# A change to a kernel

A Trainium2 kernel in raw Bass. Each change is traced through the code before it is run; then its result is given, and at the end why.

## The inputs

From the reference program:

~~~python
D_MODEL = 1024
BATCH = 1
SEQ = 256
DEPTH = 2
GRID_W = 64
HEAD_DIM = 128
ATTN_WIDTH = D_MODEL
N_HEADS = ATTN_WIDTH // HEAD_DIM
N_KV_HEADS = 2
GROUP = N_HEADS // N_KV_HEADS
KV_WIDTH = N_KV_HEADS * HEAD_DIM
Q_BLOCK = 128
ROPE_THETA = 10000.0
ROPE_HALF = HEAD_DIM // 2
POOL_WINDOWS = (2, 4, 8, 16)
N_POOL_GROUPS = 4
POOL_WIDTH = D_MODEL // 2
POOL_GROUP_DIM = POOL_WIDTH // N_POOL_GROUPS
IN_COLS = ATTN_WIDTH + 2 * KV_WIDTH + POOL_WIDTH + 2 * D_MODEL
N_PEER_HEADS = 8
PEER_QUERY_DIM = 512
SUBKEY_DIM = PEER_QUERY_DIM // 2
N_KEYS = 128
N_EXPERTS = N_KEYS * N_KEYS
PEER_TOPK = 16
TOKEN_BLOCK = 128
N_ADA = 6
EPS = 1e-6
DEPTH_2 = 4
N_MIXERS = 3
HEAD_DIM_2 = 64
ROT_DIM = HEAD_DIM_2 // 4
ROPE_THETA_2 = 500000.0
NORM_EPS = 1e-6
D_FF = 4 * D_MODEL
DIFF_HEADS = D_MODEL // (2 * HEAD_DIM_2)
DIFF_QK_WIDTH = DIFF_HEADS * 2 * HEAD_DIM_2
DIFF_V_DIM = 2 * HEAD_DIM_2
DIFF_IN = 2 * DIFF_QK_WIDTH + DIFF_HEADS * DIFF_V_DIM
DENSE_Q_BLOCK = 128
MOBA_TOPK = 3
def setup_inputs(seed=0):
    out = dict(first_inputs(seed))
    for name, value in second_inputs(seed + 1).items():
        if name != "x":
            out[name + "_2"] = value
    return out
def setup_inputs(seed=0):
    import zlib
    import numpy as np
    out = dict(_drawn_inputs(seed))
    spreads = {}
    factors = {'q_norm_w': 8.0,
     'k_norm_w': 8.0,
     'pool_scale': 2.972,
     'mlp_norm_g_2': 3.204,
     'diff_lam_q2_2': 4.059,
     'diff_subln_g_2': 3.852,
     'swa_b_in_2': 25.668,
     'swa_sinks_2': 18.377,
     'final_norm_g_2': 7.86}
    for name, (base, spread) in spreads.items():
        noise = np.random.default_rng([zlib.crc32(name.encode()), seed]).standard_normal(out[name].shape)
        drawn = base * np.exp(spread * noise) if base else spread * noise
        out[name] = __import__('jax').numpy.asarray(drawn.astype(out[name].dtype))
    for name, factor in factors.items():
        out[name] = (out[name] * factor).astype(out[name].dtype)
    return out
~~~

## The kernel

This version passes the check below. Parts that the changes do not touch are left out, as marked.

~~~python
from contextlib import ExitStack
import concourse.bass as bass
import numpy as np
from concourse import mybir
F32 = mybir.dt.float32
F32R = mybir.dt.float32r
I32 = mybir.dt.int32
U32 = mybir.dt.uint32
ALU = mybir.AluOpType
ACT = mybir.ActivationFunctionType
AX = mybir.AxisListType.X
P = 128
D = 1024
S = 256
NT = S // P
KC = D // P
UC = 512
RING = 4
RING2 = 2
NPC = 4
DEPTH = 2
# ... lines 22 to 31 left out
NSET = 4
# ... lines 33 to 42 left out
SWA_UNITS = [(D, 256), (0, UC), (UC, 256), (UC + 256, 256)]
# ... lines 44 to 47 left out
COFF = {}
CW = 0
for _n, _w in CONSTS:
    COFF[_n] = (CW, CW + _w)
    CW += _w
CRES = COFF["m8"][0]
def const_table():
    t = np.zeros((P, CW), np.float32)
    def put(name, a):
        lo, hi = COFF[name]
# ... lines 58 to 71 left out
    for w in POOL_WINDOWS:
        lo = np.clip(tok - w // 2, 0, S)
# ... lines 74 to 105 left out
DIFF = Mixer(16, 2, 128, 2048, 2, 1, 16, 0.125, "causal")
# ... lines 107 to 113 left out
    def __init__(self, ring=RING):
        self.ring = ring
# ... lines 116 to 118 left out
        self.norm = 0
        self.xn = 0
# ... lines 121 to 135 left out
NMIX = 4
DENSE_AT = {2: 1, 3: 2, 4: 3}
SOON_AT = {1: 1, 2: 2, 3: 3}
SWA_HIGH_AT = {13: 0, 15: 1, 16: 2, 17: 3}
SPREAD_AT = {3: 1, 6: 2, 9: 3}
# ... lines 141 to 147 stand in the diff
NCH = len(CHUNKS)
ROWS_TAKEN = [1 + sum(CHUNKS[i][1] != CHUNKS[i - 1][1] for i in range(1, c + 1)) for c in range(NCH)]
ASKED = {1: 2, 2: 3, 4: 4, 6: 5, 8: 6, 10: 7}
SUM_AT = {u: q for q, u in enumerate(SUMS)}
def unit_table():
    at, n = {}, [0] * RING
    for u, slot in FIRST_UNITS + LATER_UNITS:
        n[slot] += 1
        at[u] = (slot, 16 * n[slot])
    return at
UNIT_AT = unit_table()
FIRST_ADA = [("ada", n) for n in range(4, 10)]
INS1 = ["x", "c", "ada_w", "ada_b", "norm_mix_w", "w_in", "q_norm_w", "k_norm_w", "w_attn_o",
        "pool_mix_w", "pool_scale", "w_pool_o", "w_out", "norm_ffn_w", "w_query", "sub_keys",
# ... lines 162 to 166 left out
def program(nc, T, out):
    with ExitStack() as ctx:
        def sb(name, shape, dt=F32):
            return ctx.enter_context(nc.sbuf_tensor(name, shape, dt))
        def sem(name):
            return ctx.enter_context(nc.semaphore(name))
        ctx.enter_context(nc.allow_non_contiguous_dma(reason="small parameter vectors"))
        const = sb("const", [P, CRES])
        def cst(name):
            lo, hi = COFF[name]
            return const[:, lo:hi]
        ident = cst("ident")
        x = sb("x_res", [P, NT, D])
        xn = sb("xn", [P, NT, D])
# ... lines 181 to 187 left out
        ring = sb("ring", [P, RING, KC, UC])
# ... lines 189 to 191 left out
        prow = sb("prow", [P, P])
        pcol = sb("pcol", [P, P])
        modc = sb("modc", [P, 48])
        cact = sb("cact", [P, KC])
        aff = sb("aff", [P, 4, KC])
        wrow = sb("wrow", [P, 4, P])
        st = sb("st", [P, 64])
        sm = sb("sm", [P, 2, NT, S])
        pr = sb("pr", [P, 2, NT, S])
        pT = sb("pT", [P, 2, NT, S])
        rope_t = sb("rope_t", [P, 4, 256])
# ... lines 203 to 225 left out
        psS = ctx.enter_context(nc.psum_tensor("psS", [P, 2, 512], F32))
# ... lines 227 to 277 left out
        def idx_at(cb):
            return psS[:, 0, 32 * (cb % 2):32 * (cb % 2) + TOPK]
        def w_at(cb):
            return psS[:, 0, 32 * (cb % 2) + 16:32 * (cb % 2) + 32]
        mixw = sm[:, 0, :, :].rearrange("p t s -> p (t s)").rearrange("p (g n) -> p g n", g=NPG)
# ... lines 283 to 290 stand in the diff
        def split_tensor(name, shape, at):
            return nc.alloc_sbuf_tensor_at(name, shape, F32R, offset=at)
# ... lines 293 to 301 left out
        def xT_full(g):
            buf = (pr, pT)[g // 2][:, :, :, :].rearrange("p a b s -> p (a b) s")
            return buf[:, 2 * (g % 2):2 * (g % 2) + 2, :]
        def square_scrap(i):
            if i < 8:
                return xn[:, 1, i * P:(i + 1) * P]
# ... lines 308 to 314 left out
        def part(p, which, kind, w):
# ... lines 316 to 321 stand in the diff
        pre_acc = sem("first_mix_partial_sums_ready")
        pre_sum = sem("first_mix_sums_done")
        late_ld = [sem(f"late_unit_quarter_loaded{i}") for i in range(6)]
        late_read = sem("late_unit_quarter_read")
        mix_acc_ready = sem("next_mix_partial_sums_ready")
        mix_done = sem("next_mix_sum_done")
# ... lines 328 to 330 left out
        s_pool = sem("pool_windows_loaded_again")
        s_masks = sem("masks_loaded")
        s_par = sem("params_loaded")
# ... lines 334 to 379 left out
        v_ld = [sem(f"v_set_landed{i}") for i in range(NSET)]
# ... lines 381 to 385 left out
        last_sum = sem("last_expert_sum_done")
# ... lines 387 to 391 left out
        it_used = sem("indices_by_pair_copied")
# ... lines 393 to 395 left out
        xr_ready = sem("token_rows_in_psum")
# ... lines 397 to 401 left out
        hi_ready = sem("piece_high_ready")
# ... lines 403 to 416 left out
        dchain = sem("dve_step")
# ... lines 418 to 420 left out
        arrive = sem("layer_arrived")
        go = sem("layer_go")
        waits_met = sem("waits_met")
        cleared = [ld, sk_ld, late_ld, q_ld, [late_read, mix_acc_ready, mix_done, gates_read, q0_ld, s_par, s_wide, s_poolw, x_ready, n_sq, n_rec, n_rstd,
# ... lines 425 to 432 left out
        def wait_loop(eng, s, value, alone=False):
            eng.wait_ge(s, value)
            if alone and not isinstance(value, int):
                eng.sem_inc(waits_met, 1)
        def layer_end(eng, l):
            eng.sem_inc(arrive, 1)
            eng.wait_ge(go, l + 1)
            eng.sem_inc(waits_met, 1)
        block = ctx.enter_context(nc.Block())
        @block.sync
        def _(sp):
# ... lines 444 to 450 left out
                             .rearrange("p (k n) -> p k n", k=KC), src).then_inc(ld[slot], 16)
# ... lines 452 to 466 stand in the diff
            sp.dma_start(rows2[32:64, :], T["mlp_norm_g_2"].rearrange("l (r j) -> (l r) j", j=P)).then_inc(s_rows, 16)
# ... lines 468 to 478 stand in the diff
                    unit(("ada", n), cols_of(T["ada_w"][l], n * UC, UC), *free)
# ... lines 480 to 483 left out
                if l:
                    sp.wait_ge(last_sum, l)
# ... lines 486 to 489 left out
                w_in(1, pre_acc, 2)
# ... lines 491 to 493 left out
                for g in range(2):
                    lo = (3 * g + 2) * D
                    sp.dma_start(rowb[:, g, :], T["ada_b"][l][lo:lo + D].rearrange("(a d) -> a d", a=1).to_broadcast([P, D])).then_inc(s_wide, 16)
                w_in(2, *split(0))
# ... lines 498 to 503 stand in the diff
                w_in(6, *split(4))
# ... lines 505 to 514 left out
                def keys_load(h):
                    sp.dma_start((pr if h < 2 else skn)[:, h % 2, :, :], T["sub_keys"][l][h].rearrange("q n d -> n q d")).then_inc(sk_ld[h % 2], 16)
                def late_quarters(*quarters):
                    for j in quarters if l + 1 < DEPTH else [j for j in quarters if j < 8]:
                        if LATE_BEFORE[j] is not None:
                            sp.wait_ge(late_read, LATE_BEFORE[j] + 1)
                        n, k = j // 4, 2 * (j % 4)
                        src = cols_of(T["ada_w"][l], (10 + n) * UC, UC) if n < 2 else cols_of(T["ada_w"][l + 1], (n - 2) * UC, UC)
                        sp.dma_start(late_at[LATE_BUF[j]], src[:, k:k + 2, :]).then_inc(late_ld[LATE_BUF[j]], 16)
                sp.wait_ge(tr_used, 4 + 5)
                late_quarters(0, 1)
                sp.wait_ge(pv_done, GQA.nout)
                late_quarters(2, 3, 4, 5)
                keys_load(0)
# ... lines 529 to 541 stand in the diff
                query_load(2)
                sp.wait_ge(lin_done, 8 + 11)
                keys_load(2)
                for h in range(3, PH):
                    sp.wait_ge(q_done, 2 * h - 2)
                    query_load(h)
                    if h > 3:
# ... lines 549 to 568 stand in the diff
                slot = i // 3
                if m is DIFF:
# ... lines 571 to 583 left out
                for n, (lo, cols) in enumerate(units):
# ... lines 585 to 588 left out
                    if i == 0 and n == 1:
                        sp.wait_ge(x_done, 2 * DEPTH + 2)
# ... lines 591 to 599 left out
                with sp.Fori(0, 3) as r:
                    for k, src in enumerate((down[2 * r], up[2 * r + 2], down[2 * r + 1], up[2 * r + 3])):
                        wait_loop(sp, lo_ready, 16 * r + NPC * (u0 + k - RING2 + 1))
                        at = (u0 + k) % RING2
                        dst = ring[:, at, :, :].rearrange("p k n -> p (k n)")
                        sp.dma_start(dst.rearrange("p (k n) -> p k n", k=KC if k % 2 else 4), src).then_inc(ld[at], 16)
# ... lines 606 to 610 left out
            sp.dma_start(out[0].rearrange("(t p) d -> p t d", p=P), xn[:, :, :]).then_inc(s_out, 16)
            sp.wait_ge(s_out, 16)
        @block.tensor
        def _(pe):
            def tr_group(C, srcs):
                if C.tr >= 2:
                    pe.wait_ge(tr_used, C.tr - 1)
                for n, src in enumerate(srcs):
# ... lines 619 to 632 stand in the diff
                    pe.wait_ge(lin_used, C.lin - 1)
# ... lines 634 to 639 left out
            def linear_by_k(C, lhs, kc, rhs, at):
# ... lines 641 to 643 left out
                for k in range(kc):
                    at(k)
# ... lines 646 to 695 left out
            def attention(C, m, v_piece=None, late=None, v_at=DENSE_AT, early=None):
# ... lines 697 to 699 left out
                for i in range(m.nsub + 4):
# ... lines 701 to 704 left out
                    if i < m.nsub:
                        g = C.sc + i
                        qb, kb, lo, hi = m.score_operands(i)
# ... lines 708 to 748 left out
            def mix_sum(n, first=False):
                acc = ada_acc[:, n % 2, :] if first else mix_acc[n]
                pe.wait_ge(pre_acc if first else mix_acc_ready, n + 1)
                for j in range(4):
# ... lines 753 to 768 stand in the diff
                acc = ada_acc[:, q % 2, :]
                row = {4: psS[:, 1, :], 5: psT[:, 1, :], 10: psS[:, 1, :], 11: psS[:, 1, :]}
                if n in row:
                    mm = pe.matmul(row[n], ones, acc, start=True, stop=True)
                else:
                    for j in range(4):
                        mm = pe.matmul(psS[:, 0, 4 * n + j:4 * n + j + 1], acc[:, j * P:(j + 1) * P], ones[:, 0:1],
# ... lines 776 to 782 stand in the diff
                C = Counts()
# ... lines 784 to 790 stand in the diff
                            ada_sum(3 + n)
                        if p == 3 and n == 7:
                            ada_sum(8)
                    return at
                for n in range(8):
# ... lines 796 to 803 stand in the diff
                                lo = COFF["pool"][0] + (g * NT + kt) * S
                                mm = pe.matmul(psT[:, g // 2, (g % 2) * S:(g % 2 + 1) * S],
                                               proj[:, kt, 1536 + g * P:1536 + (g + 1) * P], const[:, lo:lo + S],
# ... lines 807 to 827 left out
                later = l + 1 < DEPTH
# ... lines 829 to 846 left out
                def normed_rows(t, bank):
                    C.xn += 1
                    pe.wait_ge(xn_ready, C.xn)
# ... lines 850 to 914 left out
                def indices_by_pair(c):
                    pe.wait_ge(ri_ready, c + 1)
                    if c == 1:
                        pe.wait_ge(it_used, 1)
                    pe.matmul(idx_at(c), rep_i[:, c % 2, :], cst("g16"), start=True, stop=True,
                              skip_group_check=True).then_inc(it_done, 1)
                def weights_by_pair(c):
                    pe.wait_ge(rw_ready, c + 1)
                    if c + 1 < NCH:
                        pe.wait_ge(it_used, c + 2)
                    pe.matmul(w_at(c), rep_w, cst("g16"), start=True, stop=True, skip_group_check=True).then_inc(wt_done, 1)
                def expert_sum(c):
                    t = CHUNKS[c][1]
                    last = c >= NCH - NT
                    pe.wait_ge(wst_ready, c + 1)
# ... lines 930 to 935 stand in the diff
                                mm = pe.matmul(lin[32 * b:32 * b + 32, 2 * half + t, :], wst[:, c % 2, 4 * b + s, :],
                                               vrow(SETROWS * s + b)[:, half * 512:(half + 1) * 512], start=False, stop=last and s == NSET - 1,
                                               skip_group_check=True)
                        if c < NCH - 1:
                            mm.then_inc(v_free, 1)
                        elif s == NSET - 1:
                            mm.then_inc(last_sum, 1)
# ... lines 943 to 1003 left out
                tile_query(0, 0)
                pe.wait_ge(lin_used, lin0 + 6)
                rows_back(0)
                tile_scores(0, 0)
# ... lines 1008 to 1014 stand in the diff
                pe.wait_ge(tr_used, C.tr)
# ... lines 1016 to 1025 left out
                    merged_group(1, g, lin[:, g, :])
                pe.wait_ge(q_ld[0], 16)
# ... lines 1028 to 1033 stand in the diff
                half_linear(2, 1, xT, KC, out_columns(0), merged_copied)
                half_linear(3, 1, xT, KC, out_columns(1))
# ... lines 1036 to 1038 left out
                C.norm += 1
# ... lines 1040 to 1049 left out
                for b in range(4):
                    mm = pe.matmul(lin[:, b, :], ident, cst("zero"), start=True, stop=False, skip_group_check=True)
# ... lines 1052 to 1056 left out
                for c in range(1, NCH):
                    weights_by_pair(c)
# ... lines 1059 to 1065 stand in the diff
            pe.transpose(psT[:, 0, 0:80], rows2[0:80, :], ident[0:80, 0:80]).then_inc(p_tr, 1)
            pe.wait_ge(p_col, 1)
            def row_groups(C, first, used=None):
# ... lines 1069 to 1072 left out
                for k in range(2 * first, 2 * first + 4, 2):
                    tr_group(C, [x[:, t, (k + b) * P:(k + b + 1) * P] for b in range(2) for t in range(NT)])
            def linear2(cols, tr0=None, between=None):
                for p in range(NPC):
# ... lines 1077 to 1079 left out
                    if between is not None:
# ... lines 1081 to 1228 left out
        def _(act):
            chain = [0]
            def link(ins):
                chain[0] += 1
                ins.then_inc(achain, 1)
                act.wait_ge(achain, chain[0])
            def norm(C, layer=None):
# ... lines 1236 to 1242 stand in the diff
                        act.wait_ge(n_sq, 2 * n + 1)
                    elif n:
                        act.wait_ge(n_rstd, n)
                    if layer is not None:
                        wait_loop(act, x_done, 2 * layer + (t + 1), alone=True)
                    act.activation(tokb[:, 0, :], x[:, t, :], ACT.Square, accum_out=st[:, t:t + 1]).then_inc(n_sq, 1)
                act.wait_ge(n_rec, n + 1)
                act.activation(st[:, 4:6], st[:, 2:4], ACT.Sqrt).then_inc(n_rstd, 1)
                C.norm += 1
                C.xn += 2
# ... lines 1253 to 1289 left out
            act.activation(cact[:, :], cact[:, :], ACT.Silu).then_inc(s_cact, 1)
            act.wait_ge(s_const, 32)
            for l in range(DEPTH):
                C = Counts()
                chain[0] = 0
                norm(C, l)
# ... lines 1296 to 1301 stand in the diff
                    if n:
# ... lines 1303 to 1310 left out
                for n in range(8):
# ... lines 1312 to 1314 left out
                    if n == 3:
                        act.wait_ge(hn_sq, 1)
                        act.activation(st[:, 44:64], st[:, 24:44], ACT.Sqrt).then_inc(hn_rs, 1)
# ... lines 1318 to 1334 left out
                    if n == 5:
                        act.wait_ge(pl_mm, 2)
                        act.wait_ge(p_col, 1)
                        for g in range(NPG):
# ... lines 1339 to 1345 stand in the diff
                    act.wait_ge(*rec)
                    act.activation(st[:, 4 + t:5 + t], st[:, 2 + t:3 + t], ACT.Sqrt).then_inc(rstd, 1)
                def keys_copy(h):
                    act.wait_ge(sk_done, h + 1)
                    act.activation(skT[h % 2].rearrange("p a k -> p (a k)"), psS[:, 1, :], ACT.Copy).then_inc(sk_used, 1)
                def tile_query_copy(h, t):
                    act.wait_ge(q_done, 1 + CHUNKS.index((h, t)))
                    act.activation(qTx[:, :, t * P:(t + 1) * P], psS[:, 1, :].rearrange("p (b n) -> p b n", b=4), ACT.Copy).then_inc(q_used, 1)
                def query_copies(h):
                    keys_copy(h)
                    for half in range(2):
                        act.wait_ge(q_done, 2 * h + half + 1)
                        lo = 2 - 2 * half
                        act.activation(qTx[:, lo:lo + 2, :].rearrange("p a s -> p (a s)"), psS[:, 1, :], ACT.Copy).then_inc(q_used, 1)
                def token_rows(t):
                    act.activation(x_row, tokb[:, t, :], ACT.Copy).then_inc(xr_ready, 1)
# ... lines 1362 to 1403 left out
            norm(C, DEPTH)
            C.x = 1
            def row_squares(C):
                act.wait_ge(x_ready, C.x)
                n = C.norm
# ... lines 1409 to 1412 left out
                C.norm += 1
            def row_rstd(C, i):
                act.wait_ge(n_rec, C.norm)
                act.activation(st[:, 4:6], st[:, 2:4], ACT.Sqrt).then_inc(n_rstd, 1)
                act.wait_ge(n_rstd, i + 2)
            def high_at(slot, landed, q0, kind, w, first=False, pieces=range(NPC)):
# ... lines 1419 to 1424 stand in the diff
                    if not first:
                        wait_loop(act, pc_used, q0 + (p + 1 - NPC))
                    act.activation(part(p, 0, kind, w), raw_piece(slot, p, kind, w), ACT.Copy).then_inc(hi_ready, 1)
            def high(kind="flat", w=D):
                q0 = NPC * C.unit
                slot, landed = C.next_slot()
                high_at(slot, landed, q0, kind, w, first=(q0 == 0))
            def high_with_xT(C, gains, kind="flat", w=D):
                q0 = NPC * C.unit
                slot, landed = C.next_slot()
                high_at(slot, landed, q0, kind, w, first=(q0 == 0), pieces=range(0, 2))
                xT_high(C, gains, 0, 4)
                high_at(slot, landed, q0, kind, w, first=(q0 == 0), pieces=range(2, NPC))
# ... lines 1438 to 1450 left out
            for i, m in enumerate(MIXERS2):
# ... lines 1452 to 1475 left out
                def head_rstd(h0, done):
                    act.wait_ge(hn_sq, done)
                    act.activation(st[:, 44:60].rearrange("p (t h) -> p t h", t=NT)[:, :, h0:h0 + 4],
                                   st[:, 24:40].rearrange("p (t h) -> p t h", t=NT)[:, :, h0:h0 + 4], ACT.Sqrt).then_inc(hn_rs, 1)
                def beside(i):
# ... lines 1481 to 1485 left out
                    if m is not MOBA:
                        at = O_HIGH_AT if m is DIFF else SWA_HIGH_AT
# ... lines 1488 to 1503 left out
                def relu(n, b):
# ... lines 1505 to 1507 left out
                    act.activation(rl(b), (psS, psT)[b][:, :, :].rearrange("p b n -> p (b n)"), ACT.Relu).then_inc(rl_done, 1)
# ... lines 1509 to 1541 left out
        def _(dve):
            chain = [0]
            def link(ins):
                chain[0] += 1
                ins.then_inc(dchain, 1)
                dve.wait_ge(dchain, chain[0])
# ... lines 1548 to 1550 left out
            def restart_chain():
                dve.sem_clear(dchain)
                chain[0] = 0
            def norm(C, gain_row=None):
                n = C.norm
                dve.wait_ge(n_sq, 2 * n + 2)
                link(dve.tensor_scalar(st[:, 2:4], st[:, 0:2], 1.0 / D, EPS, ALU.mult, ALU.add))
                link(dve.reciprocal(st[:, 2:4], st[:, 2:4]))
                dve.sem_inc(n_rec, 1)
                dve.wait_ge(n_rstd, n + 1)
                for t in range(NT):
                    if gain_row is None:
                        dve.tensor_scalar(xn[:, t, :], x[:, t, :], st[:, 4 + t:5 + t], None, ALU.mult).then_inc(xn_ready, 1)
                    else:
                        to = gain_row[1]
                        link(dve.scalar_tensor_tensor(out=to[:, t, :], in0=x[:, t, :], scalar=st[:, 4 + t:5 + t], in1=gain_row[0],
                                                      op0=ALU.mult, op1=ALU.mult))
                C.norm += 1
                C.xn += 2
            def row_stats(C):
                dve.wait_ge(n_sq, 2 * C.norm + 2)
# ... lines 1572 to 1587 left out
            def tr_all(C, scale=None, shift=None):
                for k in range(0, KC, 2):
                    tr_copy(C, lambda b: xT[:, k + b, :],
                            None if scale is None else (lambda b: scale[:, k + b:k + b + 1]),
                            None if shift is None else (lambda b: shift[:, k + b:k + b + 1]))
# ... lines 1593 to 1727 left out
            def first_low(n, p):
                slot = UNIT_AT["in", n][0] if n else 0
                dve.wait_ge(hi_ready, NPC * n + p + 1)
                dve.tensor_tensor(part(p, 1, "flat", D), raw_unit(slot)[:, p * D:(p + 1) * D], part(p, 0, "flat", D).bitcast(F32),
                                  ALU.subtract).then_inc(lo_ready, 1)
# ... lines 1733 to 1765 left out
            def late_quarters(lo, hi, last):
                for j in range(lo, min(hi, last)):
                    n = j // 4
                    q = SUM_AT["ada", 10 + n] if n < 2 else None
                    acc = mix_acc[n - 2] if q is None else ada_acc[:, q % 2, :]
                    dve.wait_ge(late_ld[LATE_BUF[j]], LATE_LANDED[j])
                    if j % 4 == 0 and q is not None:
                        dve.wait_ge(s_ada, q - 1)
                    if j == 16:
                        dve.wait_ge(sk_done, 1)
                    for b in range(2):
                        k, w = 2 * (j % 4) + b, late_at[LATE_BUF[j]][:, b, :]
                        if k == 0:
                            ins = dve.tensor_scalar(acc, w, cact[:, 0:1], None, ALU.mult)
                        else:
                            ins = dve.scalar_tensor_tensor(out=acc, in0=w, scalar=cact[:, k:k + 1], in1=acc, op0=ALU.mult, op1=ALU.add)
                        link(ins)
                    dve.sem_inc(late_read, 1)
                    if j % 4 == 3:
                        dve.sem_inc(acc_ready if n < 2 else mix_acc_ready, 1)
            def mod_columns(a, w):
                lo = 24 * a
                if a:
                    dve.wait_ge(s_ada, SUM_AT["ada", 9] + 1)
                sums = psS[:, 0, lo:lo + 16] if a else mix_sums[:, :]
                link(dve.tensor_tensor(modc[:, lo:lo + 16], sums, pcol[:, lo:lo + 16], ALU.add))
                link(dve.tensor_scalar(aff[:, a, :], modc[:, lo + 8:lo + 16], 1.0, None, ALU.add))
                link(dve.tensor_tensor(aff[:, a, :], aff[:, a, :], pcol[:, w:w + 8], ALU.mult))
# ... lines 1794 to 1798 left out
            dve.memset(one_col, 1.0).then_inc(pchain, 1)
# ... lines 1800 to 1813 stand in the diff
                dve.wait_ge(p_tr, 1)
# ... lines 1815 to 1823 stand in the diff
                first_low(0, 1)
                first_xT(C, 2)
                first_xT_low(1)
                first_low(0, 2)
# ... lines 1828 to 1830 left out
                def lows(n, p0):
                    first_low(n, p0)
                    if p0 == 0:
                        first_low(n, 1)
# ... lines 1835 to 1841 left out
                link(dve.tensor_scalar(r, r, 1.0 / P, EPS, ALU.mult, ALU.add))
# ... lines 1843 to 1848 stand in the diff
                lows(5, 0)
# ... lines 1850 to 1858 left out
                def rotate(t, r):
# ... lines 1860 to 1862 left out
                    co = cst("cos")[:, t * 64 + r * 32:t * 64 + (r + 1) * 32].rearrange("p (a f) -> p a f", a=1).to_broadcast([P, nh, 32])
# ... lines 1864 to 1894 left out
                later = l + 1 < DEPTH
                late = QUARTERS if later else 8
# ... lines 1897 to 1919 left out
                def residual_row(t, u):
# ... lines 1921 to 1923 left out
                    dve.tensor_tensor(x[:, t, cols], x[:, t, cols], xn[:, 1 - t, cols], ALU.add).then_inc(lin_used, 1)
# ... lines 1925 to 1928 left out
                def norm_row(t):
# ... lines 1930 to 1934 left out
                    dve.tensor_scalar(xn[:, 1 - t, :], x[:, t, :], st[:, 4 + t:5 + t], None, ALU.mult).then_inc(xn_ready, 1)
# ... lines 1936 to 1985 left out
                def topk_part(c, part):
# ... lines 1987 to 2019 left out
                        link(dve.tensor_tensor(m(2 + q), down(posfl[:, q, :]), along(cst("iota")), ALU.is_equal))
# ... lines 2021 to 2034 left out
                def take_indices(c):
                    dve.wait_ge(it_done, c + 1)
                    dve.tensor_copy(eidxT[:, c % 4, :], idx_at(c)).then_inc(it_used, 1)
                def dots(c, after=None):
# ... lines 2039 to 2041 left out
                    dve.wait_ge(xr_ready, ROWS_TAKEN[c])
# ... lines 2043 to 2058 left out
                    if c + 1 < NCH:
# ... lines 2060 to 2062 left out
                def stationaries(c):
# ... lines 2064 to 2067 left out
                    dve.tensor_tensor(wst[:, c % 2, :, :].rearrange("p (b s) n -> p b s n", b=4),
                                      cst("m32").rearrange("p (a s n) -> p a s n", a=1, s=4).to_broadcast(grid),
                                      w_at(c).rearrange("p (b s n) -> p b s n", b=4, s=4).to_broadcast(grid),
                                      ALU.mult).then_inc(wst_ready, 1)
# ... lines 2072 to 2079 stand in the diff
                pool_gated(1, 1, 0)
# ... lines 2081 to 2085 left out
                def norm_second():
                    norm_row(1)
                    C.norm += 1
# ... lines 2089 to 2095 stand in the diff
                if later:
                    dve.wait_ge(mix_done, NMIX)
                    link(dve.tensor_copy(mix_sums[:, :], psS[:, 0, 256:256 + 4 * NMIX]))
                dots(1, {3: [lambda: rows_back(1)],
                         7: [lambda: stationaries(0), lambda: topk_part(2, 0), lambda: topk_part(2, 1)],
                         11: [lambda: topk_part(2, 2), lambda: topk_part(2, 3)]})
                stationaries(1)
                dots(2, {4 * i + 3: [lambda i=i, half=half: topk_part(3 + i // 2, 2 * (i % 2) + half) for half in range(2)] for i in range(4)})
                stationaries(2)
                for c in range(3, NCH):
# ... lines 2106 to 2131 left out
                for t in range(NT):
                    if t == 0:
                        dve.wait_ge(v_free, NSET * 2 * PH)
                    else:
                        dve.sem_inc(arrive, 1)
                        wait_loop(dve, last_sum, l + 1)
# ... lines 2138 to 2143 left out
                dve.wait_ge(go, l + 1)
                dve.sem_inc(waits_met, 1)
# ... lines 2146 to 2169 left out
            dve.wait_ge(rope_cs, DEPTH)
            dve.wait_ge(s_masks, 32)
            for i, m in enumerate(MIXERS2):
# ... lines 2173 to 2190 left out
                if m is SWA:
                    dve.wait_ge(s_late, 32)
                    dve.wait_ge(n_rstd, i + 2)
                    def projected(n, done):
                        lo, w = SWA_UNITS[n]
# ... lines 2196 to 2334 left out
        def _(pool):
            table = {"u": T["expert_u"].rearrange("l e d -> (l e) d"), "v": T["expert_v"].rearrange("l e d -> (l e) d")}
            for l in range(DEPTH):
# ... lines 2338 to 2355 left out
                def v_rows(q):
                    c, s = q // NSET, q % NSET
                    if s == 0:
                        pool.wait_ge(it_used, c + 1)
# ... lines 2360 to 2387 left out
def kernel(**inputs):
# ... lines 2389 to 2392 left out
    for name in INS1 + INS2:
        a = np.ascontiguousarray(inputs[name])
        arrays[f"in_{name}"] = a
        tensors[name] = nc.dram_tensor(f"in_{name}", a.shape, mybir.dt.from_np(a.dtype), kind="ExternalInput").ap()
    arrays["in_consts"] = const_table()
    tensors["consts"] = nc.dram_tensor("in_consts", (P, CW), F32, kind="ExternalInput").ap()
# ... lines 2399 to 2402 left out
~~~

## The check

Each version is built for the chip and then run in the instruction-level simulator with its race detector on. The run must end, and the outputs must be finite and agree with the reference within bounds. A version can fail by a data race, a semaphore race, a deadlock, NaN or inf, wrong values, a read of memory that it has not written, or a refusal by the build. The simulator fills memory that was never written with NaN and refuses most reads of bytes that still belong to an earlier tile. The race detector takes semaphore waits and drains, with what follows from them, as order. Queue order serves between TensorE's matmuls and transposes, except in the row-tile case below; on another engine it does not order a compute instruction's write after an earlier compute instruction's read, whatever the distance. It also counts as data races, when nothing orders them, two engines on one PSUM bank and 32-partition quadrant, reads included; two matmuls from different row tiles of one tiling mode into one bank and quadrant; and two Pool instructions in which different Q7 cores both read or both write the same 16 partitions, the cores being counted from each operand's start partition. A wait on an engine's compute instruction covers its earlier compute instructions. Most reads of SBUF or PSUM bytes last written under another tensor's name are refused, padding included.

## Change 1, to the kernel above

~~~diff
--- before.py
+++ after.py
@@ -141,7 +141,7 @@
 O_HIGH_AT = {5: 0, 7: 1, 9: 2, 12: 3}
 SUMS = [("ada", n) for n in range(4, 12)]
 QUARTERS = 4 * (2 + NMIX)
-LATE_BUF = [0, 1, 2, 3, 4, 5, 0, 1, 2, 3, 4, 5, 1, 3, 0, 2, 1, 3, 0, 2, 4, 5, 1, 3]
+LATE_BUF = [0, 1, 2, 3, 4, 5, 0, 1, 2, 3, 4, 5, 1, 3, 0, 2, 1, 3, 0, 2, 1, 3, 4, 5]
 LATE_BEFORE = [max([i for i in range(j) if LATE_BUF[i] == LATE_BUF[j]], default=None) for j in range(QUARTERS)]
 LATE_LANDED = [16 * LATE_BUF[:j + 1].count(LATE_BUF[j]) for j in range(QUARTERS)]
 CHUNKS = [(0, 0), (1, 0), (0, 1), (1, 1)] + [(h, t) for h in range(2, PH) for t in range(NT)]
@@ -283,8 +283,8 @@
         ones = prow[:, :]
         late_at = [proj[:, b % 2, (b // 2) * 2 * UC:(b // 2 + 1) * 2 * UC].rearrange("p (k n) -> p k n", n=UC) for b in range(4)]
         late_at += [cst("pool")[:, b * 2 * UC:(b + 1) * 2 * UC].rearrange("p (k n) -> p k n", n=UC) for b in range(2)]
-        mix_acc = [cst("causal"), cst("band"), pr[:, 0, :, :].rearrange("p a b -> p (a b)")]
         mix_sums = modc[:, 0:4 * NMIX]
+        mix_acc = [cst("causal"), cst("band"), pr[:, 0, :, :].rearrange("p a b -> p (a b)"), rope_t[:, :, :].rearrange("p a n -> p (a n)")[:, UC:2 * UC]]
         ada_acc = rope_t[:, :, :].rearrange("p (a b) n -> p a (b n)", a=2)
         sc2 = xn[:, :, :].rearrange("p t (b n) -> p (t b) n", n=256)
         bias_row = vbuf[:, 0:2, :].rearrange("p a d -> p (a d)")
@@ -316,6 +316,7 @@
             a = ws[:, p, which, 0:w]
             return a.rearrange("p (k n) -> p k n", k=KC) if kind == "block" else a
         s_const = sem("const_loaded")
+        s_tables = sem("tables_loaded")
         s_c = sem("c_loaded")
         s_wide = sem("wide_params_loaded")
         pre_ld = [sem(f"first_mix_unit_loaded{i}") for i in range(NMIX)]
@@ -452,15 +453,25 @@
             def cols_of(w, lo, n):
                 return w.rearrange("(k p) n -> p k n", p=P)[:, :, lo:lo + n]
             sp.dma_start(cact[:, :], T["c"].rearrange("a (k p) -> p (a k)", p=P)).then_inc(s_c, 16)
+            def params(l):
+                sp.dma_start(prow[0:48, :], T["ada_b"][l].rearrange("(r j) -> r j", j=P)).then_inc(s_par, 16)
+                sp.dma_start(prow[48:56, :], T["norm_mix_w"][l].rearrange("(r j) -> r j", j=P)).then_inc(s_par, 16)
+                sp.dma_start(prow[56:64, :], T["norm_ffn_w"][l].rearrange("(r j) -> r j", j=P)).then_inc(s_par, 16)
+                sp.dma_start(prow[64:72, :], T["c"].rearrange("a (r j) -> (a r) j", j=P)).then_inc(s_par, 16)
+                sp.dma_start(prow[72:76, :], T["pool_scale"][l].rearrange("(r j) -> r j", j=P)).then_inc(s_par, 16)
             for n in range(NMIX):
                 sp.dma_start(ring[:, n, :, :], cols_of(T["ada_w"][0], n * UC, UC)).then_inc(pre_ld[n], 16)
-            sp.dma_start(x[:, :, :], T["x"][0].rearrange("(t p) d -> p t d", p=P)).then_inc(s_const, 16)
-            sp.dma_start(const[:, :], T["consts"][:, 0:CRES]).then_inc(s_const, 16)
+                if n == 1:
+                    params(0)
+                if n == 2:
+                    sp.dma_start(x[:, :, :], T["x"][0].rearrange("(t p) d -> p t d", p=P)).then_inc(s_const, 16)
+                    sp.dma_start(const[:, 0:P], T["consts"][:, 0:P]).then_inc(s_const, 16)
             sp.wait_ge(pre_acc, 1)
             def first_unit(w):
                 for p in range(NPC):
                     sp.dma_start(ring[:, 0, 2 * p:2 * p + 2, :], cols_of(w, 0, UC)[:, 2 * p:2 * p + 2, :]).then_inc(in0_ld[p], 16)
             first_unit(T["w_in"][0])
+            sp.dma_start(const[:, P:CRES], T["consts"][:, P:CRES]).then_inc(s_tables, 16)
             sp.dma_start(posi[:, :], T["positions_2"].rearrange("a (t p) -> p (a t)", p=P)).then_inc(s_rows, 16)
             sp.dma_start(sinks[:, :], T["swa_sinks_2"].to_broadcast([P, 16])).then_inc(s_rows, 16)
             sp.dma_start(rows2[0:32, :], T["attn_norm_g_2"].rearrange("l (r j) -> (l r) j", j=P)).then_inc(s_rows, 16)
@@ -468,11 +479,6 @@
             for slot in range(2):
                 sp.dma_start(rows2[64 + 8 * slot:72 + 8 * slot, :], T["diff_subln_g_2"][slot:slot + 1, :].to_broadcast([8, P])).then_inc(s_rows, 16)
             for l in range(DEPTH):
-                sp.dma_start(prow[0:48, :], T["ada_b"][l].rearrange("(r j) -> r j", j=P)).then_inc(s_par, 16)
-                sp.dma_start(prow[48:56, :], T["norm_mix_w"][l].rearrange("(r j) -> r j", j=P)).then_inc(s_par, 16)
-                sp.dma_start(prow[56:64, :], T["norm_ffn_w"][l].rearrange("(r j) -> r j", j=P)).then_inc(s_par, 16)
-                sp.dma_start(prow[64:72, :], T["c"].rearrange("a (r j) -> (a r) j", j=P)).then_inc(s_par, 16)
-                sp.dma_start(prow[72:76, :], T["pool_scale"][l].rearrange("(r j) -> r j", j=P)).then_inc(s_par, 16)
                 def w_in(n, *free):
                     unit(("in", n), cols_of(T["w_in"][l], n * UC, UC), *free)
                 def ada(n, *free):
@@ -498,6 +504,8 @@
                 ada(6, *summed(4))
                 w_in(3, *split(1))
                 ada(7, *summed(5))
+                if l:
+                    sp.dma_start(cst("pool"), T["consts"][:, COFF["pool"][0]:COFF["pool"][1]]).then_inc(s_pool, 16)
                 w_in(4, *split(2))
                 w_in(5, *split(3))
                 ada(8, *summed(6))
@@ -529,13 +537,10 @@
                 late_quarters(6, 7)
                 query_load(0)
                 keys_load(1)
-                late_quarters(*range(8, 16), 20, 21, 16, 17)
+                late_quarters(*range(8, 16), 22, 23, 16, 17)
                 sp.wait_ge(s_ada, SUM_AT["ada", 11] + 1)
                 sp.dma_start(m8[:, :], T["consts"][:, CRES:CW]).then_inc(s_m8, 16)
-                late_quarters(18, 19, 22, 23)
-                if l + 1 < DEPTH:
-                    sp.wait_ge(mix_done, NMIX)
-                    sp.dma_start(cst("pool"), T["consts"][:, COFF["pool"][0]:COFF["pool"][1]]).then_inc(s_pool, 16)
+                late_quarters(18, 19, 20, 21)
                 sp.wait_ge(lin_done, 8 + 7)
                 query_load(1)
                 sp.wait_ge(lin_done, 8 + 10)
@@ -549,20 +554,22 @@
                         sp.wait_ge(sk_done, h - 1)
                     keys_load(h)
                 sp.wait_ge(v_free, NSET * 2 * PH)
+                sp.wait_ge(xr_ready, ROWS_TAKEN[-1])
+                sp.wait_ge(arrive, 4 * l + 4)
+                sp.sem_inc(waits_met, 1)
+                for group in cleared:
+                    for s in group:
+                        sp.sem_clear(s)
+                sp.sem_inc(go, 1)
+                if l + 1 < DEPTH:
+                    params(l + 1)
                 for s in range(NSET):
                     sp.wait_ge(v_ld[s], (l + 1) * VLANDED)
                 first_unit(T["w_in"][l + 1] if l + 1 < DEPTH else T["diff_w_in_2"][0])
                 if l + 1 == DEPTH:
                     for name in ("causal", "band"):
                         sp.dma_start(cst(name), T["consts"][:, COFF[name][0]:COFF[name][1]]).then_inc(s_masks, 16)
-                    sp.wait_ge(xr_ready, ROWS_TAKEN[-1])
                     sp.dma_start(expert_gain, T["final_norm_w"].rearrange("(a d) -> a d", a=1).to_broadcast([P, D])).then_inc(s_fin, 16)
-                sp.wait_ge(arrive, 4 * l + 4)
-                sp.sem_inc(waits_met, 1)
-                for group in cleared:
-                    for s in group:
-                        sp.sem_clear(s)
-                sp.sem_inc(go, 1)
             C = Counts(RING2)
             C.slot[0] = -1
             for i, m in enumerate(MIXERS2):
@@ -619,14 +626,16 @@
                     mm = pe.transpose(psT[:, C.tr % 2, n * P:(n + 1) * P], src, ident)
                 mm.then_inc(tr_done, 1)
                 C.tr += 1
-            def tr_all(C, buf):
+            def tr_all(C, buf, between=None):
                 for k in range(0, KC, 2):
+                    if k == 4 and between is not None:
+                        between()
                     tr_group(C, [buf[:, t, (k + b) * P:(k + b + 1) * P] for b in range(2) for t in range(NT)])
-            def norm(C):
+            def norm(C, between=None):
                 C.norm += 1
                 C.xn += 2
                 pe.wait_ge(xn_ready, C.xn)
-                tr_all(C, xn)
+                tr_all(C, xn, between)
             def linear(C, lhs, kc, rhs, cols):
                 pair = 2 * (C.lin % 2)
                 if C.lin >= 2:
@@ -753,16 +762,6 @@
                     mm = pe.matmul(psS[:, 0, 256 + 4 * n + j:256 + 4 * n + j + 1], acc[:, j * P:(j + 1) * P],
                                    one_col if first else cst("iota")[:, 1:2], start=True, stop=True, skip_group_check=True)
                 mm.then_inc(pre_sum if first else mix_done, 1)
-            def last_mix_sum():
-                lo = 256 + 4 * (NMIX - 1)
-                for j in range(4):
-                    for k in range(KC):
-                        at = QUARTERS - 4 + k // 2
-                        if j == 0 and k % 2 == 0:
-                            pe.wait_ge(late_ld[LATE_BUF[at]], LATE_LANDED[at])
-                        mm = pe.matmul(psS[:, 0, lo + j:lo + j + 1], late_at[LATE_BUF[at]][:, k % 2, j * P:(j + 1) * P], cact[:, k:k + 1],
-                                       start=(k == 0), stop=(k == KC - 1), skip_group_check=True)
-                mm.then_inc(mix_done, 1)
             def ada_sum(n):
                 q = SUM_AT["ada", n]
                 pe.wait_ge(acc_ready, q + 1)
@@ -776,7 +775,7 @@
                                        start=True, stop=True)
                 mm.then_inc(s_ada, 1)
             pe.wait_ge(pchain, 2)
-            for n in range(NMIX):
+            for n in range(2):
                 mix_sum(n, first=True)
             pe.wait_ge(s_const, 32)
             for l in range(DEPTH):
@@ -784,7 +783,9 @@
                 pe.wait_ge(s_par, 80)
                 pe.transpose(psT[:, 0, 0:76], prow[0:76, :], ident[0:76, 0:76]).then_inc(p_tr, 1)
                 C.tr = 0
-                norm(C)
+                if l == 0:
+                    mix_sum(2, first=True)
+                norm(C, None if l else lambda: mix_sum(3, first=True))
                 def sums_in(n):
                     def at(p):
                         if p == 2 and 1 <= n < 5:
@@ -796,8 +797,7 @@
                     first_linear(C, n, sums_in(n))
                     if n == 4:
                         pe.wait_ge(gate_read, 1)
-                        if l:
-                            pe.wait_ge(s_pool, 16)
+                        pe.wait_ge(s_pool if l else s_tables, 16)
                         pe.wait_ge(lin_used, 4)
                         for g in range(NPG):
                             for kt in range(NT):
@@ -930,6 +930,8 @@
                     for s in range(NSET):
                         if s == 2 and 0 < c < NCH - 2:
                             indices_by_pair(c + 2)
+                        if c == NCH - 1 and s == NSET - 1:
+                            pe.sem_inc(arrive, 1)
                         pe.wait_ge(v_ld[s], l * VLANDED + 64 * (c + 1))
                         for half in range(2):
                             for b in range(4):
@@ -1008,7 +1010,6 @@
                 if later:
                     for n in range(NMIX - 1):
                         mix_sum(n)
-                    last_mix_sum()
                 second_tile_attn(5, KC)
                 pe.wait_ge(lin_used, lin0 + 4)
                 half_linear(3, 1, mixT, 4, poolw[:, :, 0:UC])
@@ -1028,6 +1029,9 @@
                 pe.wait_ge(sk_used, 2)
                 tile_query(1, 0)
                 tile_scores(1, 0)
+                if later:
+                    pe.wait_ge(it_used, 1)
+                    mix_sum(NMIX - 1)
                 def merged_copied(k):
                     if k % 4 == 0:
                         pe.wait_ge(tr_used, tr2 + k // 4 + 1)
@@ -1059,7 +1063,8 @@
                     if c in ASKED and c > 1:
                         query_keys(ASKED[c])
                     expert_sum(c)
-                layer_end(pe, l)
+                pe.wait_ge(go, l + 1)
+                pe.sem_inc(waits_met, 1)
             C = Counts(RING2)
             C.slot[0] = -1
             pe.wait_ge(s_rows, 96)
@@ -1236,7 +1241,7 @@
                 if C.x:
                     act.wait_ge(x_ready, C.x)
                 if layer is not None:
-                    act.activation(st[:, 11:12], cst("iota")[:, 0:1], ACT.Sqrt)
+                    act.activation(st[:, 11:12], ident[:, 0:1], ACT.Sqrt)
                 n = C.norm
                 for t in range(NT):
                     if t:
@@ -1296,6 +1301,10 @@
                 def first_high(n, p):
                     slot, landed = UNIT_AT["in", n] if n else (0, None)
                     if n == 0:
+                        if l == 0:
+                            act.wait_ge(pre_acc, 3 + p // 2)
+                        elif p == 0:
+                            act.wait_ge(last_sum, l)
                         act.wait_ge(in0_ld[p], 16 * l + 16)
                     elif p == 0:
                         act.wait_ge(ld[slot], landed)
@@ -1339,7 +1348,7 @@
                             a = act.activation(mixT[:, g, :], psT[:, g // 2, (g % 2) * S:(g % 2 + 1) * S], ACT.Copy, scale=pcol[:, 72 + g:73 + g])
                         a.then_inc(pl_cp, 1)
                 attention(C, GQA)
-                act.activation(st[:, 11:12], cst("iota")[:, 0:1], ACT.Sqrt)
+                act.activation(st[:, 11:12], ident[:, 0:1], ACT.Sqrt)
                 def norm_row(t, ready, rec, rstd):
                     act.wait_ge(*ready)
                     act.activation(tokb[:, t, :], x[:, t, :], ACT.Square, accum_out=st[:, t:t + 1]).then_inc(n_sq, 1)
@@ -1419,6 +1428,8 @@
                 first_of_all = isinstance(landed, int) and landed == 0
                 if pieces[0] == 0 and not first_of_all:
                     wait_loop(act, ld[slot], landed)
+                if first_of_all:
+                    act.wait_ge(last_sum, DEPTH)
                 for p in pieces:
                     if first_of_all:
                         act.wait_ge(in0_ld[p], 16 * DEPTH + 16)
@@ -1800,14 +1811,14 @@
             dve.wait_ge(pchain, 2)
             dve.wait_ge(s_cact, 1)
             dve.sem_inc(x_done, 2)
-            for n in range(NMIX):
+            def first_mix_unit(n):
                 dve.wait_ge(pre_ld[n], 16)
                 if n >= 2:
                     dve.wait_ge(pre_sum, n - 1)
                 partial_sums(ada_acc[:, n % 2, :], [ring[:, n, k, :] for k in range(KC)], pre_acc)
+            for n in range(3):
+                first_mix_unit(n)
             dve.wait_ge(s_const, 32)
-            dve.wait_ge(pre_sum, NMIX)
-            link(dve.tensor_copy(mix_sums[:, :], psS[:, 0, 256:256 + 4 * NMIX]))
             for l in range(DEPTH):
                 C = Counts()
                 restart_chain()
@@ -1815,9 +1826,17 @@
                 link(dve.memset(ones, 1.0))
                 dve.tensor_copy(pcol[:, 0:76], psT[:, 0, 0:76]).then_inc(p_col, 1)
                 dve.wait_ge(p_col, 1)
-                mod_columns(0, 48)
-                norm(C)
-                first_low(0, 0)
+                if l == 0:
+                    norm(C)
+                    first_mix_unit(3)
+                    first_low(0, 0)
+                    dve.wait_ge(pre_sum, NMIX)
+                    link(dve.tensor_copy(mix_sums[:, :], psS[:, 0, 256:256 + 4 * NMIX]))
+                    mod_columns(0, 48)
+                else:
+                    mod_columns(0, 48)
+                    norm(C)
+                    first_low(0, 0)
                 first_xT(C, 0)
                 first_xT(C, 1)
                 first_xT_low(0)
@@ -1843,6 +1862,8 @@
                 link(dve.reciprocal(r, r))
                 dve.sem_inc(hn_sq, 1)
                 dve.wait_ge(s_wide, 80)
+                if l == 0:
+                    dve.wait_ge(s_tables, 16)
                 gate_row(0, 0, psS[:, 1, :])
                 gate_row(0, 1, psT[:, 1, :])
                 dve.sem_inc(gate_read, 1)
@@ -2072,8 +2093,7 @@
                 dve.wait_ge(s_m8, 16)
                 for step in range(4):
                     topk_part(0, step)
-                if later:
-                    dve.wait_ge(mix_done, NMIX)
+                late_quarters(20, 22, late)
                 gated(1, 0, 2)
                 pool_gated(1, 0, 3)
                 merged(1, 0)
@@ -2089,7 +2109,7 @@
                     C.xn += 2
                     C.x += 1
                 dots(0, {3: [lambda: row_columns(1, 0, lin_bank), lambda: row_columns(1, 1, lin_bank)],
-                         7: [lambda: topk_part(1, 0), lambda: topk_part(1, 1)],
+                         7: [lambda: late_quarters(22, 24, late), lambda: topk_part(1, 0), lambda: topk_part(1, 1)],
                          11: [lambda: topk_part(1, 2), lambda: topk_part(1, 3), lambda: residual_row(1, 0), lambda: residual_row(1, 1)],
                          13: [norm_second],
                          14: [lambda: scaled_columns(1, lin_bank)]})
~~~

### Trace

1. The hunks in diff order.
   - `LATE_BUF`: entries 20..23 go from 4,5,1,3 to 1,3,4,5.
   - `mix_acc`: gains a fourth entry, the second half of `rope_t`, the same bytes as `ada_acc[:, 1, :]`.
   - `s_tables`: a new semaphore.
   - Preamble: `params(0)` moves before the loop, and const is split into `[0:P]` on `s_const` and `[P:CRES]` on `s_tables`.
   - The pool reload moves into layer 1.
   - Late quarters are issued as 22,23,16,17 and then 18,19,20,21, without the `mix_done` wait.
   - SP layer end: arrive, clear and go now precede the `v_ld` waits, `first_unit` and the mask loads, and `params(l + 1)` follows go.
   - PE: `between` in `norm`, `last_mix_sum` removed, `mix_sum` 2 and 3 moved, early `arrive`, later `mix_sum(NMIX - 1)`.
   - ACT: Sqrt preload from `ident`, plus `pre_acc` and `last_sum` waits.
   - DVE: `first_mix_unit(3)` follows norm in layer 0, an `s_tables` wait, `late_quarters(20,22)` and `(22,24)`, and the `mix_done` wait removed.

2. Late buffers.
   - `LATE_BEFORE` for 16..23 is 12,13,14,15,16,17,10,11, so SP waits `late_read` at 13,14,15,16,17,18,11,12.
   - `LATE_LANDED[20]`: buffer 1 occurs at 1,7,12,16,20, giving 80. `LATE_LANDED[22]`: buffer 4 occurs at 4,10,22, giving 48.
   - SP issues 22 after 10, and 20 after 16, so each buffer's counts arrive in order.
   - DVE reads 20 and 21 after 16..19, whose calls are in lines left out. The load of 21 needs `late_read` 18, which quarters 0..17 supply. No cycle.
   - With `late` equal to 8 in the last layer, `range(20, 8)` is empty.

3. Does the fourth accumulator overwrite `ada_acc[:, 1, :]` while PE still reads unit 11 (q=7)? SP executes `sp.wait_ge(s_ada, SUM_AT["ada", 11] + 1)`, value 8, before loading 20. DVE waits for that load, so the write follows PE's read. PE's own read raises `mix_done`, and DVE waits for `NMIX` before copying the sums and before the next layer reuses the accumulator.

4. Can PE's `mix_sum(3)` stall DVE?
   - PE waits `it_used` 1 and `mix_acc_ready` 4. The fourth increment comes at step 7 of `dots(0)`.
   - Before it, step 3 runs `row_columns(1, 0)` and `(1, 1)`. `merged_copied` waits `tr_used` `tr2+1` and `tr2+2`, which matches copies of the two `merged_group` banks, and PE issues those before `mix_sum(3)`.
   - `residual_row(1, ...)`, which consumes the `half_linear(2,1)` and `(3,1)` that follow, is at step 11.
   - `topk_part(1, 0)` needs `tile_scores(1, 0)`, also issued earlier.
   - The site of `indices_by_pair(0)` is in lines left out. On the printed lines no cycle appears.

5. Is psS bank 0 shared in time? `mix_sum(3)` writes columns 268..271. The `it_used` 1 wait puts DVE's read of `idx_at(0)` before it. DVE reads the sums only after `mix_done` 4. The Trainium skill's page on PSUM says a collision is per bank and quadrant, reads included. Around this point DVE is in `dots(0)` and top-k, and no printed read of psS bank 0 lies there. Each column uses `start=True` with no accumulation, so cleared bits harm nothing.

6. The removed DVE `mix_done` wait before `gated(1, 0, 2)`. It covered `mix_acc[0..2]` and the direct PE reads of the late buffers. The direct reads are gone. Sums 0..2 precede `second_tile_attn(5, KC)` on PE, so a DVE wait on later PE work covers them; the skill's page on TensorE says matmuls complete in program order. Quarters 20 and 21, in `proj[:, 1]`, are read before `gated`; 22 and 23 lie in the pool table.

7. Layer 0 start on DVE.
   - Units 0, 1 and 2 run; unit 2 waits `pre_sum` 1.
   - After `p_tr`, `norm` raises `xn_ready` twice. `first_mix_unit(3)` then waits `pre_sum` 2 and raises `pre_acc` to 4.
   - PE: sums 0 and 1, `s_const` 32 (x 16 + ident 16), `s_par` 80, transpose, sum 2 on `pre_acc` 3, two transpose groups, then sum 3 on `pre_acc` 4. Only the third group asks `tr_used` 1.
   - DVE reaches `first_xT` after `pre_sum` 4, which PE gives without any `tr_used`. No deadlock.
   - `first_low(0, 0)` needs `hi_ready` 1, from ACT after `pre_acc` 3 and `in0_ld[0]`; SP issued that load after `pre_acc` 1.

8. `aff` now follows `norm` in layer 0. `norm(C)` multiplies by `st` alone, and `first_xT` on DVE comes after `mod_columns(0, 48)`. ACT's part of the transposed x is in lines left out.

9. Does `first_high` write over units 2 and 3? `ws` is 4 pieces × 2 × 1024 floats = 8192, two ring slots of 4096. The waits `3 + p // 2` give 3 for pieces 0,1 and 4 for pieces 2,3, which covers both units if `ws` lies over slots 2 and 3. Piece lows follow `hi_ready`.

10. Tables. Before `s_tables`, the printed layer-0 users need only `ident`: transposes, plus the Sqrt preload, which now reads `ident[:, 0:1]`, 0 or 1 and finite. `mix_sum(first)` uses `one_col`. PE waits `s_tables` before the pool matmul; DVE waits before `gate_row`, and `rotate` comes later. The late loads into the pool table follow `pv_done`, hence PE's wait. In layer 1 the reload follows go and its reader waits `s_pool` 16. That count formerly crossed the layer-0 clear, so it is not cleared.

11. Early `arrive` on PE.
   - The Trainium skill's page on PSUM warns that a sequencer increment is not completion of earlier matmuls. After it come a `v_ld` wait, the last set's matmuls and `last_sum`.
   - `v_ld` and `last_sum` are waited with totals over layers, so the clear leaves them alone. PE's last `v_free` is covered by SP's wait of 64.
   - Who overwrites operands before `last_sum`? In layer 1 ACT waits `last_sum` 1 at piece 0; in the second part `high_at` waits `last_sum` 2. DVE itself waits `last_sum` before the second tile of x, so DVE's `norm` follows through `x_done`. SP's layer-1 loads wait `last_sum` 1, and the loads after unit 1 of the second part wait `x_done` 6.
   - `first_unit` into slot 0 had no `last_sum` wait before either; PE reads V rows and `wst` here, and SP waits for V to land.
   - `params(1)` writes `prow`, last read as `ones` by `ada_sum`, which SP has waited for through `s_ada`, and after that as `m8` by DVE, which SP has waited for through `arrive`.

12. The clear. `s_par` is cleared before `params(1)` adds 80. `xr_ready` is waited before the clear on both layers. `arrive` reaches 4 and 8 once per layer. `s_masks` and `s_fin` used to be raised before the final clear and waited after it, so they are outside it.

13. Weighing. The riskiest new access is the operand area of the last expert matmuls after an early go, closed by the `last_sum` waits in `first_high` and `high_at`. Second is `mix_sum(3)` inside `dots(0)`, closed by the step order 3, 7, 11 and the `it_used` wait. What remains open lies in lines left out. The forecast is a pass.

Verdict before the run: it passes the check (chance of passing: 73 in 100).

### Result

The version passed the check. It also gave the right result on a Trainium2 chip.

## Why change 1 passed

A near version failed with a data race:

~~~text
RaceCondition: Single-core race (core 0)
WRITE(weights_split_49) without proper synchronization with prior op READ(ring) which is DVE instruction #33, but this WRITE is only synchronized with DVE instructions through #30.
Prior Instruction I-12585 : DVE TensorScalarPtr wait:S[first_mix_sums_done]>=2 out=[dt.float32@rope_t_set+512:[[1024, 128], [1, 512]]] in=[dt.float32@ring_set+12288:[[16384, 128], [1, 512]], dt.float32@cact_set:[[8, 128], [1, 1]]] op0=AluOpType.mult reverse0=False op1=AluOpType.bypass reverse1=False apply_transpose=False is_tensor_scalar_addr=False is_scalar_tensor_tensor=False is_tensor_tensor_scan=False negate_second_output=False  update:S[dve_step]++1
[cut]
~~~

From that version to this one:

~~~diff
--- before.py
+++ after.py
@@ -1008,4 +1008,7 @@
                 rows_back(0)
                 tile_scores(0, 0)
+                if later:
+                    for n in range(NMIX - 1):
+                        mix_sum(n)
                 second_tile_attn(5, KC)
                 pe.wait_ge(lin_used, lin0 + 4)
@@ -1029,6 +1032,5 @@
                 if later:
                     pe.wait_ge(it_used, 1)
-                    for n in range(NMIX):
-                        mix_sum(n)
+                    mix_sum(NMIX - 1)
                 def merged_copied(k):
                     if k % 4 == 0:
@@ -1300,5 +1302,7 @@
                     slot, landed = UNIT_AT["in", n] if n else (0, None)
                     if n == 0:
-                        if l and p == 0:
+                        if l == 0:
+                            act.wait_ge(pre_acc, 3 + p // 2)
+                        elif p == 0:
                             act.wait_ge(last_sum, l)
                         act.wait_ge(in0_ld[p], 16 * l + 16)
~~~

The tightest place is the start of layer 0. `first_mix_unit(3)` now follows `norm(C)` on DVE, so it still reads `ring[:, 3, :, :]` when ACT is free to begin `first_high(0, p)`. ACT's output, the split weights, shares bytes with the ring.

The near version's message shows this. The read is at `ring_set+12288`; a slot is 8 × 512 = 4096 elements, so that is slot 3. It goes to `rope_t_set+512` after `first_mix_sums_done` >= 2, which is unit 3, k = 0. The racing write is to `weights_split_49`. The message as printed names no engine for it, but the wait that removes the race stands in ACT's `first_high`; the other hunk only moves PE work that comes later in the layer. That write was ordered with DVE only through #30. ACT's last printed wait on DVE was `n_rec` in `norm`, and `in0_ld` rests only on SP's `pre_acc` 1, so #33 was uncovered.

Of the lines that differ, the one that guards these bytes is `act.wait_ge(pre_acc, 3 + p // 2)`: value 3 for pieces 0 and 1, after unit 2 is summed, and 4 for pieces 2 and 3, after unit 3. Previously all four units came before `norm` on DVE, so the norm handshake covered them.

The deciding rule is the check's statement: semaphore waits count as order. The early `arrive` is separately backed by the `last_sum` waits. What the moved `mix_sum` calls prevent was not run.

The trace in hindsight. Step 9 decided it: the waits 3 and 4 guard slots 2 and 3 against ACT's split weights. Step 9 left the overlap as a condition, "if `ws` lies over slots 2 and 3"; the message settles it for slot 3, at element 12288. Step 13 ranked the early go above this place, though the near version broke here.

Step 4 rests partly on left-out lines for the order inside `dots(0)`, and step 8 on ACT's unseen part; the pass settles both in the simulator. In step 11 the 64 on `v_free` is not derivable from print: the printed increments give 15 × 4 = 60 per layer, and the other four are not printed.

To carry over. When work on one engine is moved past a handshake that used to cover it, recheck every other engine that writes the same bytes, also under another tensor's name, and find for each piece written a wait or drain from which that work's completion follows.
